# A change to a kernel

A Trainium2 kernel in raw Bass. Each change is traced through the code before it is run; then its result is given, and at the end why.

## The inputs

From the reference program:

~~~python
D_MODEL = 2048
BATCH = 1
SEQ = 256
DEPTH = 1
HEAD_DIM = 64
N_FOX_HEADS = 16
N_DIL_HEADS = 16
FOX_WIDTH = N_FOX_HEADS * HEAD_DIM
DIL_WIDTH = N_DIL_HEADS * HEAD_DIM
MIX_WIDTH = FOX_WIDTH + DIL_WIDTH
ROPE_THETA = 500000.0
ROPE_DIM = HEAD_DIM // 4
DILATED_PAIRS = ((128, 1), (512, 4), (2048, 16))
Q_BLOCK = 128
PEER_HEADS = 8
PEER_N_KEYS = 128
PEER_N_EXPERTS = PEER_N_KEYS * PEER_N_KEYS
PEER_KEY_DIM = 256
PEER_HALF = PEER_KEY_DIM // 2
PEER_TOPK = 16
PEER_TOKEN_BLOCK = 128
RMS_EPS = 1e-6
IN_COLS = 3 * FOX_WIDTH + N_FOX_HEADS + 3 * DIL_WIDTH
MIX_WIDTH_2 = D_MODEL
SWA_WIDTH = 3 * MIX_WIDTH_2 // 8
SWA_HEADS = SWA_WIDTH // HEAD_DIM
SWA_KV_HEADS = SWA_HEADS // 3
SWA_GROUP = SWA_HEADS // SWA_KV_HEADS
WINDOW = 128
SWA_BLOCK = 128
REL_BUCKETS = 32
REL_MAX_DIST = 128
GLA_WIDTH = 3 * MIX_WIDTH_2 // 8
GLA_HEADS = 4
GLA_DV = GLA_WIDTH // GLA_HEADS
GLA_DK = GLA_DV // 2
GLA_LOWRANK = 16
GLA_CHUNK = 64
GATE_NORMALIZER = 16.0
GATE_LOG_MIN = -1.0
def setup_inputs(seed=0):
    out = dict(first_inputs(seed))
    for name, value in second_inputs(seed + 1).items():
        if name != "x":
            out[name + "_2"] = value
    return out
def setup_inputs(seed=0):
    import zlib
    import numpy as np
    out = dict(_drawn_inputs(seed))
    spreads = {}
    factors = {'fox_out_gain': 4.153,
     'dil_out_gain': 3.711,
     'ffn_norm_gain': 22.267,
     'swa_sinks_2': 8.0,
     'gla_gate_b_2': 3.729,
     'gla_norm_2': 10.525,
     'sb_out_norm_2': 8.475,
     'swa_out_norm_2': 4.149,
     'norm_mlp_2': 2.997}
    for name, (base, spread) in spreads.items():
        noise = np.random.default_rng([zlib.crc32(name.encode()), seed]).standard_normal(out[name].shape)
        drawn = base * np.exp(spread * noise) if base else spread * noise
        out[name] = __import__('jax').numpy.asarray(drawn.astype(out[name].dtype))
    for name, factor in factors.items():
        out[name] = (out[name] * factor).astype(out[name].dtype)
    return out
~~~

## The kernel

This version passes the check below. Parts that the changes do not touch are left out, as marked.

~~~python
from contextlib import ExitStack
import numpy as np
import concourse.bass as bass
from concourse import mybir
ALU = mybir.AluOpType
ACT = mybir.ActivationFunctionType
F32 = mybir.dt.float32
F32R = mybir.dt.float32r
BF16 = mybir.dt.bfloat16
U32 = mybir.dt.uint32
AX = mybir.AxisListType.X
P = 128
S = 256
NT = S // P
D = 2048
KT = D // P
HD = 64
EPS = 1e-6
NEG = -1e30
SUB = 8
RING = 4
WIDE = 512
IN1 = 6160
# ... lines 24 to 30 stand in the diff
PH, TOPK, NKEY = 8, 16, 128
HALF_J = 64
N1, NB1 = 440, 14
N2, NB2 = 428, 12
PEER_ROUNDS, MLP_ROUNDS = 8, 4
C_IDENT, C_IOTA = 0, 128
K_UTRI, K_ONES, K_SUF, K_GTRI, K_GBLK, K_COS, K_SIN, K_HALF, K_MASK, K_COUNT, K_STRICT = (
# ... lines 38 to 83 left out
def build(nc, a, out):
    ctx = ExitStack()
    with ctx:
        def sb(name, shape, dt=F32, stack=ctx):
            return stack.enter_context(nc.sbuf_tensor(name, shape, dt))
        def sem(name):
            return ctx.enter_context(nc.semaphore(name))
# ... lines 91 to 96 left out
        back = sb("back", [P, NT, WIDE])
        stats = sb("stats", [P, 4, 16])
        big = sb("big", [P, 18464])
        proj1 = big[:, 0:NT * IN1].rearrange("p (t n) -> p t n", t=NT)
# ... lines 101 to 106 stand in the diff
        skT = big[:, 8192:10240].rearrange("p (g n) -> p g n", g=16)
        sc = big[:, 10240:14336].rearrange("p (t g n) -> p t g n", t=NT, g=16)
        cand = big[:, 14336:16384]
        top_v = big[:, 0:512].rearrange("p (t g k) -> p t g k", t=NT, g=16)
        top_i = big[:, 512:1024].rearrange("p (t g k) -> p t g k", t=NT, g=16)
        top_f = big[:, 1024:1536].rearrange("p (t g k) -> p t g k", t=NT, g=16)
        best_v = big[:, 1536:1792].rearrange("p (t g k) -> p t g k", t=NT, g=PH)
# ... lines 114 to 137 left out
        with ExitStack() as part:
# ... lines 139 to 144 left out
            c_rest = sb("c_rest", [16, S], F32, part)
            c_mid = sb("c_mid", [16, S], BF16, part)
# ... lines 147 to 156 stand in the diff
            mask_b = sb("mask_b", [P, 3 * P], BF16, part)
            fbias = sb("fbias", [P, 16], F32, part)
# ... lines 159 to 162 left out
            gw = sb("gw", [33, 384], F32, part)
            blT = sb("blT", [33, S], F32, part)
            k_end = sb("k_end", [P, NT, 2, 384], F32, part)
            with ExitStack() as fox:
# ... lines 167 to 176 stand in the diff
            sbz = sb("sbz", [P, 4, 3 * P], F32, part)
            sbt = sb("sbt", [P, 4, 3 * P], F32, part)
            sbb = sb("sbb", [P, 4, 3 * P], F32, part)
            sb1 = sb("sb1", [P, 4, 3 * P], F32, part)
        ps = ctx.enter_context(nc.psum_tensor("ps", [P, 8, 512], F32))
        ps_flat = ps[:].rearrange("p b n -> p (b n)")
        rel_rows = nc.dram_tensor("rel_rows", (SWA_H, P, TW + 1), F32, kind="Internal").ap()
        hid_rows = nc.dram_tensor("hid_rows", (4 * PEER_ROUNDS, P, NT * WIDE), F32, kind="Internal").ap()
        ident = fix[:, C_IDENT:C_IDENT + P]
        iota = fix[:, C_IOTA:C_IOTA + P]
        def KC(at, n=P):
            return kc[:, at:at + n]
        raw_loaded = [sem(f"raw_loaded{i}") for i in range(RING)]
        hi_made, lo_made, chunk_used = sem("hi_made"), sem("lo_made"), sem("chunk_used")
        copied_out, added_out = sem("copied_out"), sem("added_out")
        hid_turned, hid_full = sem("hid_turned"), sem("hid_full")
        hid_hi, hid_lo = sem("hid_hi"), sem("hid_lo")
        spilled, reloaded = sem("spilled"), sem("reloaded")
        fix_loaded, kc_loaded, x_loaded = sem("fix_loaded"), sem("kc_loaded"), sem("x_loaded")
        gain_loaded, small_loaded, stats_set = sem("gain_loaded"), sem("small_loaded"), sem("stats_set")
        rows_stored, bias_loaded = sem("rows_stored"), sem("bias_loaded")
        squared, var_made, rooted, normed = sem("squared"), sem("var_made"), sem("rooted"), sem("normed")
        x_turned, x_hi_made, x_lo_made = sem("x_turned"), sem("x_hi_made"), sem("x_lo_made")
        qk_turned, qk_copied, scored = sem("qk_turned"), sem("qk_copied"), sem("scored")
        max_made, exp_made, counted = sem("max_made"), sem("exp_made"), sem("counted")
        p_turned, p_copied, pv_made, head_out = sem("p_turned"), sem("p_copied"), sem("pv_made"), sem("head_out")
        gate_abs, gate_soft, gate_log = sem("gate_abs"), sem("gate_soft"), sem("gate_log")
        cum_made, cum_copied, roped = sem("cum_made"), sem("cum_copied"), sem("roped")
        pick_made, c_split = sem("pick_made"), sem("c_split")
        act_step, dve_step, pool_step = sem("act_step"), sem("dve_step"), sem("pool_step")
        masks_made, rel_ready, rel_made, row_copied = sem("masks_made"), sem("rel_ready"), sem("rel_made"), sem("row_copied")
        pq_turned, pq_copied, sc_made, sc_copied = sem("pq_turned"), sem("pq_copied"), sem("sc_made"), sem("sc_copied")
        gate_diff, gate_exp, chosen_made = sem("gate_diff"), sem("gate_exp"), sem("chosen_made")
        ch_turned, ch_copied = sem("ch_turned"), sem("ch_copied")
        one1_made, is2_made, one2_made, g_summed, g_copied = sem("one1_made"), sem("is2_made"), sem("one2_made"), sem("g_summed"), sem("g_copied")
        bl_turned, bl_copied, gpre_made = sem("bl_turned"), sem("bl_copied"), sem("gpre_made")
        gla_abs, gla_soft, gla_log = sem("gla_abs"), sem("gla_soft"), sem("gla_log")
        gla_sum, gla_exp, gla_ops = sem("gla_sum"), sem("gla_exp"), sem("gla_ops")
        gla_dec, gla_decexp = sem("gla_dec"), sem("gla_decexp")
        gt_made, gt_copied, gs_made, gs_masked = sem("gt_made"), sem("gt_copied"), sem("gs_made"), sem("gs_masked")
# ... lines 217 to 222 stand in the diff
        blocks = acts = adds = 0
        for name, nb, kind in (("in1", NB1, "act"), ("out1", 4, "add"), ("query", 4, "act"),
                               ("peer", 8 * PEER_ROUNDS, "both"),
                               ("in2", NB2, "act"), ("out2", 4, "add"), ("mlp", 8 * MLP_ROUNDS, "both")):
            sections[name] = (blocks, acts, adds, nb)
            blocks += nb
            acts += {"act": nb, "add": 0, "both": nb // 2}[kind]
            adds += {"act": 0, "add": nb, "both": nb // 2}[kind]
        all_blocks, all_acts, all_adds = blocks, acts, adds
        def after(name):
            b, x, y, nb = sections[name]
            kind = {"in1": (1, 0), "query": (1, 0), "in2": (1, 0), "out1": (0, 1), "out2": (0, 1)}.get(name, (.5, .5))
# ... lines 235 to 250 stand in the diff
        def static(v):
            return isinstance(v, int)
        whole = [(0, D)]
        mix1_segs = [(0, 1024), (1024, 1024)]
        mix2_segs = [(0, 768)] + [(768 + GLA_V * i, GLA_V) for i in range(GLA_H)] + [(1536, 512)]
        norms = [(h, mix, whole), (mix, mix, mix1_segs), (h, mix, whole), (h, h, whole),
                 (h, mix, whole), (mix, mix, mix2_segs), (h, mix, whole), (h, h, whole)]
        block = ctx.enter_context(nc.Block())
        @block.sync
        def _(sp):
# ... lines 261 to 266 left out
            def gemm(name, w):
                b0, _, _, nb = sections[name]
                def blk(b, parity):
                    for c in range(SUB):
                        load(b0 + b, c, w[b, c])
                over_blocks(sp, nb, blk)
# ... lines 273 to 309 left out
        def _(pool):
            steps = [0]
            def step(ins):
                steps[0] += 1
                ins.then_inc(pool_step, 1)
                pool.wait_ge(pool_step, steps[0])
# ... lines 316 to 335 left out
            for half in range(2):
                base = 32 * half
                def batch(n, slot, half=half, base=base):
                    pool.wait_ge(is2_made, base + n + 1)
                    at = bass.ds(8 * n, 8)
# ... lines 341 to 391 left out
        def _(act):
            steps = [0]
            def step(ins):
                steps[0] += 1
                ins.then_inc(act_step, 1)
                act.wait_ge(act_step, steps[0])
            def norm(k):
# ... lines 399 to 407 left out
                if k == 5:
                    act.wait_ge(head_out, FOX_H + DIL_H + SWA_H + SB_H)
                    act.wait_ge(go_copied, GLA_H * NT)
# ... lines 411 to 418 left out
            def turn_hi(k):
                for g in range(8):
                    act.wait_ge(x_turned, 8 * k + g + 1)
                    act.activation(x_hi[:, 2 * g:2 * g + 2, :].rearrange("p k s -> p (k s)"), ps[:, 4 + g % 2, :],
                                   ACT.Copy).then_inc(x_hi_made, 1)
            def drain(B, parity, n, dst):
                act.wait_ge(chunk_used, SUB * (B + 1))
# ... lines 426 to 432 stand in the diff
                def blk(b, parity):
                    for c in range(SUB):
# ... lines 435 to 441 stand in the diff
                b0 = sections[name][0]
                def one(r):
                    for i in range(8):
                        B = b0 + 8 * r + i
                        for c in range(SUB):
                            if c == 3 and 1 <= i <= 4:
                                act.wait_ge(chunk_used, SUB * B)
# ... lines 449 to 453 left out
                                last.then_inc(copied_out, 1)
# ... lines 455 to 474 left out
            def exp_head(i, sink=None):
# ... lines 476 to 479 left out
                src, scale = (ps[:, 4 + i % 2], HD ** -0.5) if sink is None else (biased[:, i % 2], 1.0)
                act.activation(prob[:, i % 2, 0:P], src[:, 0:P], ACT.Exp, bias=s[:, 1, 0:1],
                               scale=scale, accum_out=s[:, 2, 0:1])
                last = act.activation(prob[:, i % 2, P:3 * P], src[:, P:3 * P], ACT.Exp, bias=s[:, 1, 1:2],
                                      scale=scale, accum_out=s[:, 2, 1:2])
# ... lines 485 to 518 left out
            b0, c0, _, _ = sections["peer"]
# ... lines 520 to 569 left out
            def beside(base, half):
                def extra(pos):
                    pos += base
                    if half == 0 and pos == 12:
                        reload(0)
                    if half == 0 and pos == 56:
                        act.wait_ge(gate_diff, 1)
                        act.activation(big[:, 1536:1792], big[:, 1536:1792], ACT.Exp).then_inc(gate_exp, 1)
                    if half == 0 and pos == 71:
                        act.wait_ge(ch_turned, 3)
                        for s in range(3):
                            act.activation(chosenT[:, s, :], ps[:, 4 + s // 2, S * (s % 2):S * (s % 2) + S], ACT.Copy).then_inc(ch_copied, 1)
                    for n in batches_at(half, pos - 4):
                        copy_gates(half, n)
# ... lines 584 to 594 left out
            with act.Fori(0, 2) as r:
# ... lines 596 to 598 left out
            act.wait_ge(rel_made, 1)
            act.activation(relrow[:], ps[0:SWA_H, 0, 0:TW + 1], ACT.Copy).then_inc(row_copied, 1)
# ... lines 601 to 636 stand in the diff
                    copy_qk(first + n)
                if 1 <= n <= SB_H:
                    i = n - 1
                    act.wait_ge(sb_abs, i + 1)
                    step(act.activation(sbt[:, i % 4], sbt[:, i % 4], ACT.Exp, scale=-1.0))
                    act.activation(sbt[:, i % 4], sbt[:, i % 4], ACT.Ln, bias=1.0).then_inc(sb_soft, 1)
                if 3 <= n <= SB_H + 2:
                    i = n - 3
                    act.wait_ge(sb_add, i + 1)
                    act.activation(sbw[:, i % 4], sbb[:, i % 4], ACT.Exp).then_inc(sb_exp, 1)
            norm(5)
            for t in range(NT):
                act.activation(proj2[:, t, BQ:BQ + 768], proj2[:, t, BR:BR + 768], ACT.Exp, scale=-1.0).then_inc(br_exp, 1)
            turn_hi(4)
            gemm("out2", WIDE, None)
            norm(6)
            turn_hi(5)
            rounds("mlp", 4 * PEER_ROUNDS, MLP_ROUNDS, ACT.Relu)
            norm(7)
        @block.vector
        def _(dve):
            V = nc.vector
            steps = [0]
            def step(ins):
                steps[0] += 1
                ins.then_inc(dve_step, 1)
                dve.wait_ge(dve_step, steps[0])
            gains_due = [16, 48, 64, 80, 96, 192, 208, 224]
            def norm(k):
                src, dst, segs = norms[k]
                dve.wait_ge(squared, k + 1)
                if len(segs) == 1:
                    V.tensor_scalar(stats[:, 1, :], stats[:, 0, :], 1.0 / D, EPS, ALU.mult, ALU.add).then_inc(var_made, 1)
                elif len(segs) == 2:
                    V.tensor_scalar(stats[:, 1, :], stats[:, 0, :], 1.0 / 1024, EPS, ALU.mult, ALU.add).then_inc(var_made, 1)
                else:
# ... lines 673 to 675 left out
                    V.tensor_scalar(var[:, :, 1:5], ssq[:, :, 1:5], 1.0 / GLA_V, EPS, ALU.mult, ALU.add).then_inc(var_made, 1)
# ... lines 677 to 686 left out
            def turn_lo(k):
                for g in range(8):
                    dve.wait_ge(x_hi_made, 8 * k + g + 1)
                    V.tensor_tensor(x_lo[:, 2 * g:2 * g + 2, :].rearrange("p k s -> p (k s)"), ps[:, 4 + g % 2, :],
                                    x_hi[:, 2 * g:2 * g + 2, :].rearrange("p k s -> p (k s)").bitcast(F32),
                                    ALU.subtract).then_inc(x_lo_made, 1)
            def add_block(B, parity, at):
                dve.wait_ge(chunk_used, SUB * (B + 1))
                for t in range(NT):
# ... lines 696 to 709 stand in the diff
                b0 = sections[name][0]
                def rest(r, i):
                    dve.wait_ge(hid_hi, h0 + 4 * r + i + 1)
                    pair = ps[:, 4 + 2 * (i % 2):6 + 2 * (i % 2), :].rearrange("p b n -> p (b n)")
                    V.tensor_tensor(a_lo[:, 4 * i:4 * i + 4, :].rearrange("p k s -> p (k s)"), pair,
                                    a_hi[:, 4 * i:4 * i + 4, :].rearrange("p k s -> p (k s)").bitcast(F32),
                                    ALU.subtract).then_inc(hid_lo, 1)
# ... lines 717 to 739 left out
            def max_swa(i):
# ... lines 741 to 743 left out
                s, src, dst = hs[:, i % 4], ps[:, 4 + i % 2], biased[:, i % 2]
# ... lines 745 to 883 left out
            def batch(half, n):
# ... lines 885 to 898 left out
                at = slice(8 * n, 8 * n + 8)
# ... lines 900 to 943 left out
            def beside(base, half):
                def extra(pos):
                    pos += base
                    if half == 0:
                        search(pos)
                    for n in batches_at(half, pos):
                        batch(half, n)
                    if half == 0 and pos == 124 or half == 1 and pos == 60:
                        dve.wait_ge(g_copied, 32 * half + 32)
# ... lines 953 to 963 left out
            with dve.Fori(0, 2) as r:
                phase(True, 8, r + 5, True, True, 1)
            phase(True, 8, 7, True, False, 1)
            add_block(b0 + 63, 1, 3)
# ... lines 968 to 974 stand in the diff
            dve.wait_ge(small_loaded, 16 * 7)
            dve.wait_ge(bias_loaded, 16)
            i0, i1 = FOX_H + DIL_H, FOX_H + DIL_H + SWA_H
            for n in range(i0 + 1, i1 + 3):
                if n <= i1:
                    max_swa(n - 1)
                if i0 + 2 <= n <= i1 + 1:
# ... lines 982 to 1029 stand in the diff
                    g = i1 + i
                    dve.wait_ge(scored, g + 1)
                    if i >= 4:
                        dve.wait_ge(pv_made, g - 3)
                    V.tensor_scalar(sbz[:, i % 4], ps[:, 4 + g % 2, 0:3 * P], HD ** -0.5, None, ALU.mult)
                    step(V.tensor_scalar(sbt[:, i % 4], ps[:, 4 + g % 2, 0:3 * P], -(HD ** -0.5), None, ALU.mult))
                    V.tensor_tensor(sbt[:, i % 4], sbt[:, i % 4], sbz[:, i % 4], ALU.max).then_inc(sb_abs, 1)
                if 3 <= n <= SB_H + 2:
                    i = n - 3
                    dve.wait_ge(sb_sum, i + 1)
                    V.tensor_tensor(sbb[:, i % 4], ps[:, i % 2, 0:3 * P], sbb[:, i % 4], ALU.add).then_inc(sb_add, 1)
                if 2 <= n <= SB_H + 1:
# ... lines 1042 to 1047 left out
                    V.tensor_tensor(sb1[:, i % 4, 2 * P:3 * P], sb1[:, i % 4, 2 * P:3 * P], KC(K_STRICT),
                                    ALU.mult).then_inc(sb_log, 1)
                if 4 <= n <= SB_H + 3:
# ... lines 1051 to 1053 left out
                    V.tensor_tensor(sbw[:, i % 4, 2 * P:3 * P], sbw[:, i % 4, 2 * P:3 * P], KC(K_STRICT),
                                    ALU.mult).then_inc(sb_w, 1)
                if n >= 6:
                    i = n - 6
                    g = i1 + i
                    dve.wait_ge(pv_made, g + 1)
                    for t in range(NT):
                        last = V.tensor_copy(mix[:, t, 1536 + HD * i:1536 + HD * i + HD], ps[:, 2 + g % 2, HD * t:HD * t + HD])
                    last.then_inc(head_out, 1)
            norm(5)
            for t in range(NT):
                dve.wait_ge(br_exp, t + 1)
                e, r = proj2[:, t, BQ:BQ + 768], proj2[:, t, BR:BR + 768]
                step(V.tensor_scalar(e, e, 1.0, None, ALU.add))
                step(V.reciprocal(e, e))
                step(V.tensor_tensor(e, e, r, ALU.mult))
                V.tensor_tensor(mix[:, t, 768:1536], mix[:, t, 768:1536], e, ALU.mult).then_inc(mixed2, 1)
            turn_lo(4)
            gemm("out2", WIDE, True)
            norm(6)
            turn_lo(5)
            rounds("mlp", 4 * PEER_ROUNDS, MLP_ROUNDS)
            norm(7)
        @block.tensor
        def _(pe):
            mm = pe.matmul
            def turn(k, due):
                due()
                for g in range(8):
                    if g >= 2 or k > 0:
                        pe.wait_ge(x_lo_made, 8 * k + g - 1)
                    for kk in range(2):
                        for t in range(NT):
                            at = 2 * g + kk
# ... lines 1088 to 1090 left out
            def chunk(B, parity, c, n, hi, lo):
                pe.wait_ge(lo_made, SUB * B + c + 1)
                for kk in range(2):
# ... lines 1094 to 1096 left out
                    for t in range(NT):
                        o = ps[:, bank(parity, t), 0:n]
                        xh, xl = hi[:, k, t * P:t * P + P], lo[:, k, t * P:t * P + P]
                        mm(o, xh, wh, start=(k == 0), stop=False)
# ... lines 1101 to 1107 stand in the diff
                def blk(b, parity):
                    if not static(b) or b >= 2:
# ... lines 1110 to 1116 stand in the diff
                    pe.wait_ge(copied_out, acts + 4 * r + i + 1)
                    free = h0 + 4 * r + i - 1
                    if not static(free) or free > 0:
# ... lines 1120 to 1125 left out
                def one(r, first):
                    for i in range(8):
                        if i < 2 and first:
                            pe.wait_ge(copied_out, acts)
                            pe.wait_ge(added_out, adds)
                        elif 2 <= i < 6:
                            pe.wait_ge(copied_out, acts + 4 * r + i - 1)
                        else:
                            pe.wait_ge(added_out, adds + 4 * r + (i - 5 if i >= 6 else i - 1))
# ... lines 1135 to 1197 left out
            for n in range(heads + 3):
# ... lines 1199 to 1210 left out
                if n >= 3:
                    i = n - 3
                    at = FV + HD * i if i < FOX_H else DV + HD * (i - FOX_H)
# ... lines 1214 to 1219 left out
            for g in range(8):
                if g >= 2:
                    pe.wait_ge(pq_copied, g - 1)
                for kk in range(2):
                    for t in range(NT):
                        at = 2 * g + kk
# ... lines 1226 to 1238 left out
            b0, c0, d0, _ = sections["peer"]
# ... lines 1240 to 1282 left out
            def beside(base, half):
                def extra(pos):
                    pos += base
                    if half == 0 and pos == 67:
                        turn_chosen()
                    for n in batches_at(half, pos + 1):
                        batch(half, n)
                    if half == 0 and pos == 122 or half == 1 and pos == 58:
                        pe.wait_ge(g_copied, 32 * half + 32)
# ... lines 1292 to 1302 left out
            with pe.Fori(0, 2) as r:
                phase(True, 8, r + 5, True, True)
            phase(True, 8, 7, True, False)
            pe.wait_ge(rel_ready, 1)
# ... lines 1307 to 1314 stand in the diff
                if n < i1:
                    m = n - i0
                    turn_qk(n, proj2, AQ + HD * m, AK + HD * (m // SWA_G))
# ... lines 1318 to 1321 left out
                if n >= i0 + 3:
                    i = n - 3
# ... lines 1324 to 1373 stand in the diff
                    turn_qk(g, proj2, CQ + HD * n, CK + HD * n)
                if 1 <= n <= SB_H:
# ... lines 1376 to 1382 left out
                    mm(o[:, S:3 * P], k[:, P:S], q[:, P:S], start=True, stop=True).then_inc(scored, 1)
# ... lines 1384 to 1393 left out
                if 5 <= n <= SB_H + 4:
                    i = n - 5
                    at = CV + HD * i
                    pv(i1 + i, sb_w, i + 1, sbw[:, i % 4], proj2[:, 0, at:at + HD], proj2[:, 1, at:at + HD])
            turn(4, lambda: pe.wait_ge(mixed2, NT))
# ... lines 1399 to 1402 left out
def blocks_of(w, n):
    k, m = w.shape
    return w.reshape(k // 256, 2, P, m // n, n).transpose(3, 0, 2, 1, 4)
def kernel(**inputs):
    import concourse.bacc as _bacc
    from concourse.bass_utils import run_bass_kernel_spmd as _run
    w = {k: np.asarray(v) for k, v in inputs.items()}
    arrays = {
        "w_in": blocks_of(w["w_in"][0], N1),
        "w_out": blocks_of(w["w_out"][0], WIDE),
# ... lines 1413 to 1419 stand in the diff
        "peer_sub_keys": w["peer_sub_keys"][0].reshape(16, NKEY, P).transpose(2, 0, 1),
        "fix": fixed_constants(), "kc": attention_constants(), "buck": bucket_constants(),
# ... lines 1422 to 1434 left out
~~~

## The check

Each version is built for the chip and then run in the instruction-level simulator with its race detector on. The run must end, and the outputs must be finite and agree with the reference within bounds. A version can fail by a data race, a semaphore race, a deadlock, NaN or inf, wrong values, a read of memory that it has not written, or a refusal by the build. The simulator fills memory that was never written with NaN and refuses most reads of bytes that still belong to an earlier tile.

## Change 1, to the kernel above

~~~diff
--- before.py
+++ after.py
@@ -24,7 +24,7 @@
 FQ, FK, FV, FG, DQ, DK, DV = 0, 1024, 2048, 3072, 3088, 4112, 5136
 FOX_H = DIL_H = 16
 IN2 = 5136
-AQ, AK, AV, BQ, BK, BV, BR, BL, CQ, CK, CV = 0, 768, 1024, 1280, 1664, 2048, 2816, 3584, 3600, 4112, 4624
+BQ, BK, BV, BL, AQ, AK, AV, BR, CQ, CK, CV = 0, 384, 768, 1536, 1552, 2320, 2576, 2832, 3600, 4112, 4624
 SWA_H, SWA_G = 12, 3
 GLA_H, GLA_K, GLA_V, GLA_R = 4, 96, 192, 16
 SB_H = 8
@@ -101,6 +101,15 @@
         proj2 = big[:, 0:NT * IN2].rearrange("p (t n) -> p t n", t=NT)
         mix = big[:, 12320:16416].rearrange("p (t n) -> p t n", t=NT)
         gain = big[:, 16416:18464]
+        g_log = big[:, 10272:11040].rearrange("p (t n) -> p t n", t=NT)
+        q_dec = big[:, 11040:11808].rearrange("p (t n) -> p t n", t=NT)
+        qdT = big[0:GLA_K, 11808:12320].rearrange("p (a s) -> p a s", a=4)
+        state = big[0:GLA_K, 17184:17952].rearrange("p (a n) -> p a n", a=4)
+        g_tmp = mix[:, :, 1536:1536 + 384]
+        back_flat = back[:].rearrange("p t n -> p (t n)")
+        k_inv = back_flat[:, 0:768].rearrange("p (t n) -> p t n", t=NT)
+        g_sc = back_flat[:, 768:896]
+        g_dec = back_flat[0:GLA_K, 896:896 + 4 * GLA_H]
         last_gain = big[:, 0:D]
         pq = big[:, 0:4096].rearrange("p (t n) -> p t n", t=NT)
         pqT = big[:, 4096:8192].rearrange("p (g s) -> p g s", g=16)
@@ -147,10 +156,6 @@
             c_parts = sb("c_parts", [80, 2, S], BF16, part)
             rope = sb("rope", [P, 4, 32, 8], F32, part)
             biased = sb("biased", [P, 2, 3 * P], F32, part)
-            g_log = sb("g_log", [P, NT, 384], F32, part)
-            g_tmp = sb("g_tmp", [P, 384], F32, part)
-            q_dec = sb("q_dec", [P, NT, 384], F32, part)
-            k_inv = sb("k_inv", [P, NT, 384], F32, part)
         with ExitStack() as part:
             sb("beside_x", [P, 2 * KT * S], F32, part)
             kc = sb("kc", [P, K_COLS], F32, part)
@@ -167,10 +172,6 @@
                 pick = sb("pick", [80, FOX_H, S], BF16, fox)
             with ExitStack() as swa:
                 bias_t = sb("bias_t", [P, SWA_H, S], F32, swa)
-            g_dec = sb("g_dec", [GLA_K, 4], F32, part)
-            qdT = sb("qdT", [GLA_K, 4, P], F32, part)
-            state = sb("state", [GLA_K, 4, GLA_V], F32, part)
-            g_sc = sb("g_sc", [P, P], F32, part)
             sbw = sb("sbw", [P, 4, 3 * P], F32, part)
         with ExitStack() as part:
             sb("beside_qk", [P, 1024], F32, part)
@@ -217,6 +218,7 @@
         gd_made, state_made, go_made, go_copied = sem("gd_made"), sem("state_made"), sem("go_made"), sem("go_copied")
         sb_abs, sb_soft, sb_log, sb_sum = sem("sb_abs"), sem("sb_soft"), sem("sb_log"), sem("sb_sum")
         sb_add, sb_exp, sb_w = sem("sb_add"), sem("sb_exp"), sem("sb_w")
+        qdT_cleared = sem("qdT_cleared")
         br_exp, mixed2 = sem("br_exp"), sem("mixed2")
         out_stored = sem("out_stored")
         sections = {}
@@ -235,16 +237,19 @@
             return b + nb, x + int(nb * kind[0]), y + int(nb * kind[1])
         def bank(parity, t):
             return 2 * parity + t
-        def over_blocks(eng, nb, block):
-            block(0, 0)
-            block(1, 1)
-            if nb == 4:
-                block(2, 0)
-                block(3, 1)
-            else:
-                with eng.Fori(0, nb // 2 - 1) as i:
-                    block(2 * i + 2, 0)
-                    block(2 * i + 3, 1)
+        def over_blocks(eng, nb, block, peeled=2):
+            peeled = 4 if nb == 4 else peeled
+            for b in range(peeled):
+                block(b, b % 2)
+            if nb > peeled:
+                with eng.Fori(0, (nb - peeled) // 2) as i:
+                    block(2 * i + peeled, 0)
+                    block(2 * i + peeled + 1, 1)
+        GLA_PEELED = 8
+        GLA_STEPS = GLA_H * NT
+        def gla_step(pos, at):
+            n, odd = divmod(pos - at, 2)
+            return n if not odd and 0 <= n < GLA_STEPS else -1
         GATES_AT = {0: 74, 1: 4}
         def batches_at(half, pos):
             return [m for m in range(32) if GATES_AT[half] + 3 * m // 2 == pos]
@@ -426,7 +431,7 @@
                 for t in range(NT):
                     last = act.activation(dst(t), ps[:, bank(parity, t), 0:n], ACT.Copy)
                 last.then_inc(copied_out, 1)
-            def gemm(name, n, dst):
+            def gemm(name, n, dst, peeled=2, extra=None):
                 b0, _, _, nb = sections[name]
                 def place(b):
                     return lambda t: dst[:, t, bass.ds(b * n, n)]
@@ -435,7 +440,9 @@
                         if c == 3 and dst is not None and not (static(b) and b == 0):
                             drain(b0 + b - 1, 1 - parity, n, place(b - 1))
                         split_hi(act, b0 + b, c, n)
-                over_blocks(act, nb, blk)
+                        if extra and static(b) and b >= 4:
+                            extra(SUB * (b - 4) + c)
+                over_blocks(act, nb, blk, peeled)
                 if dst is not None:
                     drain(b0 + nb - 1, 1, n, place(nb - 1))
             def rounds(name, h0, count, func):
@@ -601,36 +608,45 @@
             act.wait_ge(row_copied, 1)
             norm(4)
             turn_hi(3)
-            gemm("in2", N2, proj2)
+            def gla(pos):
+                if pos == 6:
+                    act.wait_ge(bl_turned, 1)
+                    act.wait_ge(pool_step, 3)
+                    act.activation(blT[0:GLA_R, :], ps[0:GLA_R, 4, 0:S], ACT.Copy).then_inc(bl_copied, 1)
+                if pos == 8:
+                    act.wait_ge(gla_abs, 1)
+                    step(act.activation(k_inv, g_log, ACT.Exp, scale=-1.0))
+                    act.activation(q_dec, k_inv, ACT.Ln, bias=1.0).then_inc(gla_soft, 1)
+                if pos == 10:
+                    act.wait_ge(gla_sum, 1)
+                    act.activation(g_tmp, ps[:, 4:6, 0:384], ACT.Copy)
+                    act.activation(q_dec, ps[:, 4:6, 0:384], ACT.Exp)
+                    act.activation(k_inv, ps[:, 4:6, 0:384], ACT.Exp, scale=-1.0).then_inc(gla_exp, 1)
+                if pos == 12:
+                    act.wait_ge(gla_ops, 1)
+                    act.activation(k_end[:, :, 1], k_end[:, :, 0], ACT.Exp).then_inc(gla_exp, 1)
+                if pos == 14:
+                    act.wait_ge(gla_dec, 1)
+                    act.activation(g_dec, ps[0:GLA_K, 4, 0:4 * GLA_H], ACT.Exp).then_inc(gla_decexp, 1)
+                n = gla_step(pos, 15)
+                if n >= 0:
+                    act.wait_ge(gt_made, n + 1)
+                    if n:
+                        act.wait_ge(go_made, n)
+                    act.activation(qdT[:, 2:4, :].rearrange("p a s -> p (a s)"), ps[0:GLA_K, 4, 0:S], ACT.Copy).then_inc(gt_copied, 1)
+                n = gla_step(pos, 17)
+                if n >= 0:
+                    hh, t = divmod(n, NT)
+                    act.wait_ge(go_made, n + 1)
+                    act.activation(mix[:, t, 768 + GLA_V * hh:768 + GLA_V * (hh + 1)], ps[:, 7, 0:GLA_V],
+                                   ACT.Copy).then_inc(go_copied, 1)
+            gemm("in2", N2, proj2, GLA_PEELED, gla)
             for n in range(FOX_H + DIL_H, FOX_H + DIL_H + SWA_H + 1):
                 if n < FOX_H + DIL_H + SWA_H:
                     copy_qk(n)
                 if n > FOX_H + DIL_H:
                     i = n - 1 - FOX_H - DIL_H
                     exp_head(n - 1, sinks[:, i:i + 1])
-            act.wait_ge(bl_turned, 1)
-            act.wait_ge(pool_step, 3)
-            act.activation(blT[0:GLA_R, :], ps[0:GLA_R, 0, 0:S], ACT.Copy).then_inc(bl_copied, 1)
-            for t in range(NT):
-                act.wait_ge(gla_abs, t + 1)
-                step(act.activation(k_inv[:, t], g_log[:, t], ACT.Exp, scale=-1.0))
-                act.activation(q_dec[:, t], k_inv[:, t], ACT.Ln, bias=1.0).then_inc(gla_soft, 1)
-            for t in range(NT):
-                act.wait_ge(gla_sum, t + 1)
-                act.activation(q_dec[:, t], ps[:, 0, 0:384], ACT.Exp)
-                act.activation(k_inv[:, t], ps[:, 0, 0:384], ACT.Exp, scale=-1.0).then_inc(gla_exp, 1)
-                act.wait_ge(gla_ops, 2 * t + 1)
-                act.activation(k_end[:, t, 1], k_end[:, t, 0], ACT.Exp).then_inc(gla_exp, 1)
-            for hh in range(GLA_H):
-                act.wait_ge(gla_dec, hh + 1)
-                act.activation(g_dec[:], ps[0:GLA_K, 0, 0:4], ACT.Exp).then_inc(gla_decexp, 1)
-                for t in range(NT):
-                    n = NT * hh + t
-                    act.wait_ge(gt_made, n + 1)
-                    act.activation(qdT[:, 2:4, :].rearrange("p a s -> p (a s)"), ps[0:GLA_K, 1, 0:S], ACT.Copy).then_inc(gt_copied, 1)
-                    act.wait_ge(go_made, n + 1)
-                    act.activation(mix[:, t, 768 + GLA_V * hh:768 + GLA_V * (hh + 1)], ps[:, 4, 0:GLA_V],
-                                   ACT.Copy).then_inc(go_copied, 1)
             first = FOX_H + DIL_H + SWA_H
             for n in range(SB_H + 4):
                 if n < SB_H:
@@ -696,14 +712,16 @@
                     last = V.tensor_tensor(h[:, t, at * WIDE:(at + 1) * WIDE], ps[:, bank(parity, t), :],
                                            h[:, t, at * WIDE:(at + 1) * WIDE], ALU.add)
                 last.then_inc(added_out, 1)
-            def gemm(name, n, adds):
+            def gemm(name, n, adds, peeled=2, extra=None):
                 b0, _, _, nb = sections[name]
                 def blk(b, parity):
                     for c in range(SUB):
                         if c == 3 and adds and b > 0:
                             add_block(b0 + b - 1, 1 - parity, b - 1)
                         split_lo(dve, b0 + b, c, n)
-                over_blocks(dve, nb, blk)
+                        if extra and static(b) and b >= 4:
+                            extra(SUB * (b - 4) + c)
+                over_blocks(dve, nb, blk, peeled)
                 if adds:
                     add_block(b0 + nb - 1, 1, nb - 1)
             def rounds(name, h0, count):
@@ -968,7 +986,55 @@
             norm(3)
             norm(4)
             turn_lo(3)
-            gemm("in2", N2, False)
+            def gla(pos):
+                if pos == 5:
+                    dve.wait_ge(bl_turned, 1)
+                    dve.wait_ge(kc_loaded, 32)
+                    V.memset(qdT[:, 0:2, :], 0.0).then_inc(qdT_cleared, 1)
+                if pos == 7:
+                    dve.wait_ge(gpre_made, 1)
+                    step(V.tensor_scalar(g_log, ps[:, 5:7, 0:384], -1.0, None, ALU.mult))
+                    V.tensor_tensor(g_log, ps[:, 5:7, 0:384], g_log, ALU.max).then_inc(gla_abs, 1)
+                if pos == 9:
+                    dve.wait_ge(gla_soft, 1)
+                    step(V.scalar_tensor_tensor(out=g_tmp, in0=ps[:, 5:7, 0:384], scalar=0.0, in1=q_dec,
+                                                op0=ALU.min, op1=ALU.subtract))
+                    V.tensor_scalar(g_log, g_tmp, 1.0 / 16.0, -1.0, ALU.mult, ALU.max).then_inc(gla_log, 1)
+                if pos == 11:
+                    dve.wait_ge(gla_exp, 1)
+                    V.tensor_tensor(k_end[:, :, 0], ps[:, 6:8, 0:384], g_tmp, ALU.subtract).then_inc(gla_ops, 1)
+                    V.scalar_tensor_tensor(out=q_dec, in0=q_dec, scalar=GLA_K ** -0.5, in1=proj2[:, :, BQ:BQ + 384],
+                                           op0=ALU.mult, op1=ALU.mult)
+                    V.tensor_tensor(k_inv, k_inv, proj2[:, :, BK:BK + 384], ALU.mult).then_inc(gla_ops, 1)
+                if pos == 13:
+                    dve.wait_ge(gla_exp, 2)
+                    step(V.tensor_tensor(g_tmp, k_end[:, :, 1], proj2[:, :, BK:BK + 384], ALU.mult))
+                    V.tensor_scalar(k_end[:, :, 0], g_tmp, KC(K_HALF, 1), None, ALU.mult)
+                    V.tensor_scalar(k_end[:, :, 1], g_tmp, KC(K_HALF + 1, 1), None, ALU.mult).then_inc(gla_ops, 1)
+                n = gla_step(pos, 15)
+                if n >= 0:
+                    hh, t = divmod(n, NT)
+                    if n == 0:
+                        dve.wait_ge(gla_decexp, 1)
+                        dve.wait_ge(qdT_cleared, 1)
+                    dve.wait_ge(gt_copied, n + 1)
+                    V.tensor_copy(qdT[:, 0, 0:64], qdT[:, 2, 0:64])
+                    V.tensor_copy(qdT[:, 1, 64:128], qdT[:, 2, 64:128])
+                    dve.wait_ge(gd_made, n + 1)
+                    if t == 0:
+                        step(V.tensor_copy(state[:, 1], ps[0:GLA_K, 6, 0:GLA_V]))
+                        V.scalar_tensor_tensor(out=state[:, 2], in0=state[:, 1], scalar=g_dec[:, 4 * hh + 1:4 * hh + 2],
+                                               in1=ps[0:GLA_K, 6, GLA_V:2 * GLA_V], op0=ALU.mult,
+                                               op1=ALU.add).then_inc(state_made, 1)
+                    else:
+                        V.scalar_tensor_tensor(out=state[:, 3], in0=state[:, 2], scalar=g_dec[:, 4 * hh + 2:4 * hh + 3],
+                                               in1=ps[0:GLA_K, 6, 0:GLA_V], op0=ALU.mult,
+                                               op1=ALU.add).then_inc(state_made, 1)
+                n = gla_step(pos, 16)
+                if n >= 0:
+                    dve.wait_ge(gs_made, n + 1)
+                    V.tensor_tensor(g_sc, ps[:, 5, 0:P], KC(K_GTRI), ALU.mult).then_inc(gs_masked, 1)
+            gemm("in2", N2, False, GLA_PEELED, gla)
             dve.wait_ge(copied_out, after("in2")[1])
             dve.wait_ge(kc_loaded, 32)
             V.tensor_copy(mask_b[:], KC(K_MASK, 3 * P)).then_inc(masks_made, 1)
@@ -982,48 +1048,6 @@
                     copy_p(n - 2)
                 if n >= i0 + 3:
                     out_head(n - 3, HD * (n - 3 - i0), True)
-            for t in range(NT):
-                dve.wait_ge(gpre_made, t + 1)
-                step(V.tensor_copy(q_dec[:, t], ps[:, 1 + t, 0:384]))
-                step(V.tensor_scalar(g_log[:, t], q_dec[:, t], -1.0, None, ALU.mult))
-                V.tensor_tensor(g_log[:, t], g_log[:, t], q_dec[:, t], ALU.max).then_inc(gla_abs, 1)
-                dve.wait_ge(gla_soft, t + 1)
-                step(V.scalar_tensor_tensor(out=g_tmp[:], in0=ps[:, 1 + t, 0:384], scalar=0.0, in1=q_dec[:, t],
-                                            op0=ALU.min, op1=ALU.subtract))
-                V.tensor_scalar(g_log[:, t], g_tmp[:], 1.0 / 16.0, -1.0, ALU.mult, ALU.max).then_inc(gla_log, 1)
-            for t in range(NT):
-                dve.wait_ge(gla_exp, 2 * t + 1)
-                step(V.tensor_copy(g_tmp[:], ps[:, 1, 0:384]))
-                V.tensor_tensor(k_end[:, t, 0], g_tmp[:], ps[:, 0, 0:384], ALU.subtract).then_inc(gla_ops, 1)
-                step(V.scalar_tensor_tensor(out=q_dec[:, t], in0=q_dec[:, t], scalar=GLA_K ** -0.5,
-                                            in1=proj2[:, t, BQ:BQ + 384], op0=ALU.mult, op1=ALU.mult))
-                step(V.tensor_tensor(k_inv[:, t], k_inv[:, t], proj2[:, t, BK:BK + 384], ALU.mult))
-                dve.wait_ge(gla_exp, 2 * t + 2)
-                step(V.tensor_tensor(g_tmp[:], k_end[:, t, 1], proj2[:, t, BK:BK + 384], ALU.mult))
-                step(V.tensor_scalar(k_end[:, t, 0], g_tmp[:], KC(K_HALF, 1), None, ALU.mult))
-                V.tensor_scalar(k_end[:, t, 1], g_tmp[:], KC(K_HALF + 1, 1), None, ALU.mult).then_inc(gla_ops, 1)
-            for hh in range(GLA_H):
-                dve.wait_ge(gla_decexp, hh + 1)
-                if hh == 0:
-                    step(V.memset(qdT[:, 0:2, :], 0.0))
-                for t in range(NT):
-                    n = NT * hh + t
-                    dve.wait_ge(gt_copied, n + 1)
-                    V.tensor_copy(qdT[:, 0, 0:64], qdT[:, 2, 0:64])
-                    V.tensor_copy(qdT[:, 1, 64:128], qdT[:, 2, 64:128])
-                    dve.wait_ge(gs_made, n + 1)
-                    V.tensor_tensor(g_sc[:], ps[:, 2, 0:P], KC(K_GTRI), ALU.mult).then_inc(gs_masked, 1)
-                    dve.wait_ge(gd_made, n + 1)
-                    if t == 0:
-                        step(V.tensor_copy(state[:, 1], ps[0:GLA_K, 3, 0:GLA_V]))
-                        V.scalar_tensor_tensor(out=state[:, 2], in0=state[:, 1], scalar=g_dec[:, 1:2],
-                                               in1=ps[0:GLA_K, 3, GLA_V:2 * GLA_V], op0=ALU.mult,
-                                               op1=ALU.add).then_inc(state_made, 1)
-                    else:
-                        V.scalar_tensor_tensor(out=state[:, 3], in0=state[:, 2], scalar=g_dec[:, 2:3],
-                                               in1=ps[0:GLA_K, 3, 0:GLA_V], op0=ALU.mult,
-                                               op1=ALU.add).then_inc(state_made, 1)
-                    dve.wait_ge(go_made, n + 1)
             for n in range(1, SB_H + 6):
                 if n <= SB_H:
                     i = n - 1
@@ -1101,7 +1125,7 @@
                         mm(o, xh, wl, start=False, stop=False)
                         last = mm(o, xl, wh, start=False, stop=(k == KT - 1))
                 last.then_inc(chunk_used, 1)
-            def gemm(name, k, n, kind):
+            def gemm(name, k, n, kind, peeled=2, extra=None):
                 b0, acts, adds, nb = sections[name]
                 pe.wait_ge(x_lo_made, 8 * k + 8)
                 sem_, base = (copied_out, acts) if kind == "act" else (added_out, adds)
@@ -1110,7 +1134,9 @@
                         pe.wait_ge(sem_, base + b - 1)
                     for c in range(SUB):
                         chunk(b0 + b, parity, c, n, x_hi, x_lo)
-                over_blocks(pe, nb, blk)
+                        if extra and static(b) and b >= 4:
+                            extra(SUB * (b - 4) + c)
+                over_blocks(pe, nb, blk, peeled)
             def rounds(name, h0, count):
                 b0, acts, adds, _ = sections[name]
                 def turn_hidden(r, i):
@@ -1307,8 +1333,68 @@
             pe.wait_ge(small_loaded, 16 * 7)
             mm(ps[0:SWA_H, 0, 0:TW + 1], rel[:], buck[:], start=True, stop=True).then_inc(rel_made, 1)
             turn(3, lambda: pe.wait_ge(normed, NT * 5))
-            gemm("in2", 3, N2, "act")
+            def gla(pos):
+                if pos == 3:
+                    pe.wait_ge(copied_out, sections["in2"][1] + 4)
+                    for t in range(NT):
+                        last = pe.transpose(ps[0:GLA_R, 4, t * P:t * P + P], proj2[:, t, BL:BL + GLA_R], ident)
+                    last.then_inc(bl_turned, 1)
+                if pos == 4:
+                    pe.wait_ge(bl_copied, 1)
+                    pe.wait_ge(pool_step, 3)
+                    for t in range(NT):
+                        last = mm(ps[:, 5 + t, 0:384], blT[:, t * P:t * P + P], gw[:], start=True, stop=True)
+                    last.then_inc(gpre_made, 1)
+                if pos == 7:
+                    pe.wait_ge(gla_log, 1)
+                    for t in range(NT):
+                        mm(ps[:, 4 + t, 0:384], KC(K_GTRI), g_log[:, t], start=True, stop=True)
+                        last = mm(ps[:, 6 + t, 0:384], KC(K_GBLK), g_log[:, t], start=True, stop=True)
+                    last.then_inc(gla_sum, 1)
+                if pos == 11:
+                    pe.wait_ge(gla_exp, 1)
+                    for hh in range(GLA_H):
+                        for t in range(NT):
+                            at = 4 * hh + 2 * t
+                            last = mm(ps[0:GLA_K, 4, at:at + 2], g_log[:, t, GLA_K * hh:GLA_K * (hh + 1)], KC(K_HALF, 2),
+                                      start=True, stop=True)
+                    last.then_inc(gla_dec, 1)
+                n = gla_step(pos, 14)
+                if n >= 0:
+                    hh, t = divmod(n, NT)
+                    pe.wait_ge(gs_masked, n + 1)
+                    pe.wait_ge(state_made, n + 1)
+                    if n:
+                        pe.wait_ge(go_copied, n)
+                    o = ps[:, 7, 0:GLA_V]
+                    mm(o, g_sc, proj2[:, t, BV + GLA_V * hh:BV + GLA_V * (hh + 1)], start=True, stop=False)
+                    if t:
+                        mm(o, qdT[:, 0, :], state[:, 2], start=False, stop=False)
+                    mm(o, qdT[:, 1, :], state[:, 1 if t == 0 else 3], start=False, stop=True).then_inc(go_made, 1)
+                n = gla_step(pos, 12)
+                if n >= 0:
+                    hh, t = divmod(n, NT)
+                    c0 = GLA_K * hh
+                    if n == 0:
+                        pe.wait_ge(gla_ops, 3)
+                        pe.wait_ge(gla_decexp, 1)
+                    pe.transpose(ps[0:GLA_K, 4, 0:P], q_dec[:, t, c0:c0 + GLA_K], ident)
+                    pe.transpose(ps[0:GLA_K, 4, P:S], k_inv[:, t, c0:c0 + GLA_K], ident).then_inc(gt_made, 1)
+                    if n:
+                        pe.wait_ge(state_made, n)
+                    for c in range(2):
+                        last = mm(ps[0:GLA_K, 6, GLA_V * c:GLA_V * (c + 1)], k_end[:, t, c, c0:c0 + GLA_K],
+                                  proj2[:, t, BV + GLA_V * hh:BV + GLA_V * (hh + 1)], start=True, stop=True)
+                    last.then_inc(gd_made, 1)
+                n = gla_step(pos, 13)
+                if n >= 0:
+                    pe.wait_ge(gt_copied, n + 1)
+                    if n:
+                        pe.wait_ge(gs_masked, n)
+                    mm(ps[:, 5, 0:P], qdT[:, 3, :], qdT[:, 2, :], start=True, stop=True).then_inc(gs_made, 1)
+            gemm("in2", 3, N2, "act", GLA_PEELED, gla)
             pe.wait_ge(copied_out, after("in2")[1])
+            pe.wait_ge(go_copied, GLA_STEPS)
             pe.wait_ge(masks_made, 3)
             i0, i1 = heads, heads + SWA_H
             for n in range(i0, i1 + 3):
@@ -1324,50 +1410,6 @@
                     at = AV + HD * ((i - i0) // SWA_G)
                     pv(i, p_copied, i + 1, probT[:, i % 2], proj2[:, 0, at:at + HD], proj2[:, 1, at:at + HD])
             pe.wait_ge(head_out, i1)
-            for t in range(NT):
-                last = pe.transpose(ps[0:GLA_R, 0, t * P:t * P + P], proj2[:, t, BL:BL + GLA_R], ident)
-            last.then_inc(bl_turned, 1)
-            pe.wait_ge(bl_copied, 1)
-            pe.wait_ge(pool_step, 3)
-            for t in range(NT):
-                mm(ps[:, 1 + t, 0:384], blT[:, t * P:t * P + P], gw[:], start=True, stop=True).then_inc(gpre_made, 1)
-            pe.wait_ge(gla_log, NT)
-            for t in range(NT):
-                if t:
-                    pe.wait_ge(gla_ops, 2 * t)
-                mm(ps[:, 0, 0:384], KC(K_GTRI), g_log[:, t], start=True, stop=True)
-                mm(ps[:, 1, 0:384], KC(K_GBLK), g_log[:, t], start=True, stop=True).then_inc(gla_sum, 1)
-            pe.wait_ge(gla_ops, 2 * NT)
-            for hh in range(GLA_H):
-                c0 = GLA_K * hh
-                if hh:
-                    pe.wait_ge(gla_decexp, hh)
-                for t in range(NT):
-                    last = mm(ps[0:GLA_K, 0, 2 * t:2 * t + 2], g_log[:, t, c0:c0 + GLA_K], KC(K_HALF, 2), start=True, stop=True)
-                last.then_inc(gla_dec, 1)
-                for t in range(NT):
-                    n = NT * hh + t
-                    v = proj2[:, t, BV + GLA_V * hh:BV + GLA_V * (hh + 1)]
-                    pe.transpose(ps[0:GLA_K, 1, 0:P], q_dec[:, t, c0:c0 + GLA_K], ident)
-                    pe.transpose(ps[0:GLA_K, 1, P:S], k_inv[:, t, c0:c0 + GLA_K], ident).then_inc(gt_made, 1)
-                    if n:
-                        pe.wait_ge(state_made, n)
-                    for c in range(2):
-                        last = mm(ps[0:GLA_K, 3, GLA_V * c:GLA_V * (c + 1)], k_end[:, t, c, c0:c0 + GLA_K], v, start=True, stop=True)
-                    last.then_inc(gd_made, 1)
-                    pe.wait_ge(gt_copied, n + 1)
-                    mm(ps[:, 2, 0:P], qdT[:, 3, :], qdT[:, 2, :], start=True, stop=True).then_inc(gs_made, 1)
-                    pe.wait_ge(gs_masked, n + 1)
-                    pe.wait_ge(state_made, n + 1)
-                    if n:
-                        pe.wait_ge(go_copied, n)
-                    o = ps[:, 4, 0:GLA_V]
-                    mm(o, g_sc[:], v, start=True, stop=False)
-                    if t:
-                        mm(o, qdT[:, 0, :], state[:, 2], start=False, stop=False)
-                    last = mm(o, qdT[:, 1, :], state[:, 1 if t == 0 else 3], start=False, stop=True)
-                    last.then_inc(go_made, 1)
-            pe.wait_ge(go_copied, GLA_H * NT)
             for n in range(SB_H + 6):
                 g = i1 + n
                 if n < SB_H:
@@ -1413,7 +1455,8 @@
         "peer_query": blocks_of(w["peer_query"][0], WIDE),
         "peer_down": w["peer_down"][0].reshape(P, 32, 4, SUB, 2, P).transpose(1, 3, 5, 4, 2, 0).reshape(32, SUB, P, 2, WIDE),
         "peer_up": w["peer_up"][0].reshape(P, 8, SUB, 2, 4, WIDE).transpose(1, 4, 2, 0, 3, 5).reshape(32, SUB, P, 2, WIDE),
-        "w_in_2": blocks_of(w["w_in_2"][0], N2),
+        "w_in_2": blocks_of(np.concatenate([w["w_in_2"][0][:, at:end] for at, end in (
+            (1280, 2816), (3584, 3600), (0, 1280), (2816, 3584), (3600, IN2))], axis=1), N2),
         "w_out_2": blocks_of(w["w_out_2"][0], WIDE),
         "w_mlp_in_2": blocks_of(w["w_mlp_in_2"][0], WIDE),
         "w_mlp_out_2": w["w_mlp_out_2"][0].reshape(4, SUB, 2, P, 4, WIDE).transpose(0, 4, 1, 3, 2, 5).reshape(16, SUB, P, 2, WIDE),
~~~

### Trace

1. The diff, hunk by hunk.
- Column constants: B and BL move to the front of proj2, then A, BR, C.
- New views in `big`: g_log 10272:11040, q_dec 11040:11808, qdT 11808:12320, state 17184:17952 (inside gain). g_tmp is mix columns 1536:1920. k_inv, g_sc and g_dec are in `back`.
- The old tiles for these are removed, so sbw moves down. Semaphore qdT_cleared is added.
- `over_blocks` gains `peeled`; `gla_step` is added; three gemms gain `extra`.
- ACT, DVE and PE each get `gla(pos)` on banks 4 to 7, and the serial GLA sections go. PE gains `wait_ge(go_copied, 8)` before SWA.
- The host permutes w_in_2.

2. Host order. Old ranges 1280:2816 (1536 columns), 3584:3600 (16), 0:1280, 2816:3584 (768), 3600:5136 (1536). They start at 0, 1536, 1552, 2832, 3600. AK is 1552+768 = 2320 and AV is 2576. All match. `br_exp` scratch at BQ:BQ+768 still covers exactly BQ and BK, both dead by then.

3. Are the GLA columns in proj2 before use? Its last column is 1551; four blocks give 4*428 = 1712. PE at pos 3 waits `copied_out` base+4, and ACT drains block 3 at block 4, c==3, before its split. Later drains write from column 1712 on, disjoint from every GLA read. DVE's reads follow through bl_turned.

4. Views. proj2 ends at 2*5136 = 10272, and the new views run 10272 to 12320, where mix starts. `back` holds 1024: 768+128 = 896, then 16 for g_dec, ending at 912. Shapes [P,2,384] match `ps[:, 4:6, 0:384]`. mix was read by turn(3), and PE waits all x_lo_made before gemm. g_tmp (1536:1920) does not meet ACT's output at 768:1536. SB heads write there later.

5. Loop counts. in2: 8 peeled plus Fori (12-8)/2 = 2 trips of two gives 12. in1: 2+6*2 = 14. SP keeps peeled=2 and still loads 2+5*2 = 12 blocks in order. Positions run 0 to 31; the last step is ACT at 17+14 = 31, so all eight steps fit.

6. Could the interleave deadlock? PE at 4 waits for ACT at 6. ACT must split chunks 5 and 6 while PE has used chunk 4, so two split slots suffice; the split helper is left out. DVE 7 waits PE 4, ACT 8 waits DVE 7, DVE 9 waits ACT 8, PE 7 waits DVE 9: chunk 7 is already used. ACT 10 waits PE 7. DVE 11 and PE 11 wait ACT 10. ACT 12 waits DVE 11, DVE 13 waits ACT 12, ACT 14 waits PE 11. PE 12 waits gla_ops 3 (two increments at 11, one at 13) and gla_decexp 1 (ACT 14). Every lead is at most two chunks.

7. Steady steps. PE 12: transposes 0. ACT 15: gt_copied 1. PE 13: scores 0. DVE 15: state 0. DVE 16: mask 0. PE 14: output 0, needing DVE 16, lead two. ACT 17: needs go_made 1, copies operands 1, then output 0. PE 15 waits gt_copied 2 from ACT 17, lead two. Middle trip n=4: PE 22 waits DVE 24; ACT 25 waits PE 22. Last: PE 28 waits gs_masked 8 from DVE 30; ACT 31 waits go_made 8. The drains at pos 11, 19 and 27 need chunks through pos 7, 15 and 23, which PE finishes without anything more from ACT.

8. PSUM. Bank 4: PE's 16-column decay write waits gla_exp 1, after ACT's three in-order reads. Transposes n follow PE's own gt_copied n. Bank 5: scores wait gs_masked n. Bank 6: waits state_made n. Bank 7: waits go_copied n. First uses: bank 6 and 7 readers at DVE 11 finish before gla_ops 3. DVE reads banks 5:7 at 7 and 9, and PE's next writes wait gla_log. The gemm uses banks 0 to 3, so the Trainium skill's rule that a start clears bits over its own 2 KiB bank leaves its sums intact. SWA reuses banks 4 to 7 behind `pe.wait_ge(go_copied, GLA_STEPS)`.

9. SBUF reuse. qdT rows 2:4 are rewritten by ACT after go_made n. This follows PE's score reads and, through state_made, DVE's copies. DVE rewrites rows 0:1 after gt_copied n+1, which follows go_made n. g_sc is rewritten after gs_made n+1, issued after output n-1 on PE, whose matmuls complete in order. state 1 and 2 are rewritten for n=2 after gd_made 3, behind output 1.

10. Same-engine reads after writes on DVE. Does state 2, written at 15 without `step`, reach the read at 17? gd_made 2 comes from PE after it waits state_made 1, so a semaphore chain closes it. qdT memset is closed by qdT_cleared. g_log, g_tmp and state 1 use `step`. At 11 the three operations are independent.

11. Values. Decay columns are 4*hh+2t+c; DVE takes +1 for t=0 and +2 for t=1, as the former [:,1:2] and [:,2:3]. Batching t changes no formula; k_end 0 is sum minus cumulative, with g_tmp copied from banks 4:5.

12. Is state free inside gain? norm(4) reads gain on DVE before gla. mix2 gains put the GLA gain at 768:1536, which is exactly 17184:17952. SP's placement of those six loads is left out. If they follow SP's in2 loads, the last raw chunks need a ring slot freed by chunk 91, well after pos 31 (chunk 63), and state is dead. If they precede in2, they collide. The printed lines do not decide.

13. Likewise kc_loaded 32 and pool_step 3 are now needed at pos 5 and 4; their producers are left out. kc, gw, blT and k_end sit beside x, not over x_hi and x_lo. The GLA tiles formerly over x or bias_t are exactly those moved.

14. Removed waits. SB begins behind `pe.wait_ge(head_out, i1)`, and DVE reaches it after out_head of the last SWA head. sbw now overlays bias_t, whose DVE reads precede sb_abs. norm(5) on ACT keeps go_copied 8.

15. Weighing. The printed protocol closes at every wait, with a lead of two chunks. The riskiest new access is state inside gain, with no printed line that closes it; behind it are the early kc and pool waits. No printed line shows a failure, so the forecast is a pass, with doubt on those unseen loads.

Verdict before the run: it passes the check (chance of passing: 68 in 100).

### Result

The version failed with a data race.

~~~text
RaceCondition: Single-core race (core 0)
WRITE(big) without proper synchronization with prior op WRITE(big) that updates gain_loaded to 144, but this WRITE only waited on gain_loaded >= 96. The prior op is SDMA packets on SWDGE queue 0 (qPoolDynamic) engines 0,1,2,3,4,5,6,7,8,9,10,11,12,13,14,15 (#24 on engine 0).
Prior Instruction I-3098 :  PL DMACopy out=[dt.float32@big_set+17376:[[18464, 128], [1, 192]]] in=[dt.float32@in_gla_norm_2_set:[[0, 128], [1, 192]]] queue=qPoolDynamic mode=Copy oob_is_err=True cce_op=AluOpType.bypass single_packet=False ant_dge_precooked=False  update:S[gain_loaded]+=16
Current Instruction I-10582 : DVE TensorCopy wait:S[gd_made]>=1 out=[dt.float32@big_set+17376:[[18464, 96], [1, 192]]] in=[dt.float32@ps_set+3072:[[4096, 96], [1, 192]]]  update:S[dve_step]++1
~~~

## Trying a fix

Step 12 found this fault. The DMA at big 17376, raising gain_loaded to 144, writes a GLA gain; DVE, having waited only for gain_loaded 96, writes `state[:, 1]` over the same 192 columns. `state` needs space outside gain: mix columns 0:768 of t=0 stay idle until SWA.

~~~diff
--- before.py
+++ after.py
@@ -105,5 +105,5 @@
         q_dec = big[:, 11040:11808].rearrange("p (t n) -> p t n", t=NT)
         qdT = big[0:GLA_K, 11808:12320].rearrange("p (a s) -> p a s", a=4)
-        state = big[0:GLA_K, 17184:17952].rearrange("p (a n) -> p a n", a=4)
+        state = big[0:GLA_K, 12320:13088].rearrange("p (a n) -> p a n", a=4)
         g_tmp = mix[:, :, 1536:1536 + 384]
         back_flat = back[:].rearrange("p t n -> p (t n)")
~~~

The new range 12320:13088 meets neither gain, g_tmp nor the GLA output at 768:1536. PE finished reading the old mix before `turn_lo(3)` ended, and SWA heads write there only behind `wait_ge(go_copied, GLA_STEPS)`, after the last read of state. No tile grows. The risk left is a second hidden race, for instance in `back` or in a later stage, which the first message could have masked. Chance of passing: 84 in 100.

The patched version passed the check.

The pass confirms that `state` in gain was the fault, and that nothing it hid fails the check; the patched version was not run on a chip. It cures the fault by separating the addresses, adding no wait and giving up no overlap or part of the change. Another place to mend would be a tile of its own, over neither x nor `bias_t`, untried here.

## Why change 1 failed

The deciding rule is the Trainium skill's: a DMA's data is known to have landed only at its full semaphore count. Before the change `state` had a tile of its own, which no gain load touched.

A chip is harmed too. A late DMA overwrites the state. An early one leaves norm(5) scaling the columns of GLA heads 1 to 3 on partitions 0 to 95 by state values, so a longer DVE wait on `gain_loaded` alone would not cure it. The wrong values themselves were not run.

The trace in hindsight. Step 12 found the right overlap, but left it open: "The printed lines do not decide." It asked only where SP issues the loads, while the message shows the Pool queue. The issuing lines are left out, yet `gains_due = [16, 48, 64, 80, 96, 192, 208, 224]` gives 96 for norm(4) and 192 for norm(5): six more loads of 16 are due before norm(5), and the message puts one of them in the bytes of `state[:, 1]`. No `gla` branch waits for `gain_loaded`, and the diff adds no wait on any loading queue, so nothing printed orders the new tenant against them.

Step 12 did say that loads ahead of in2 collide, but not how: it did not say that the state can also overwrite the gains. Step 15's "The printed protocol closes at every wait" speaks only of waits that exist, and the fault is an order that none of them makes. Its "No printed line shows a failure" can stand, since the issuing lines are left out. The false steps are step 12's "SP's placement of those six loads", since the reported load is on the Pool queue, and step 15's forecast of a pass, which did not follow from its own riskiest access having no closing line.

Step 13's doubts about `kc_loaded` and `pool_step` came to nothing: the first run reached the state copy of pos 15, which lies behind both waits, and the patched version passed.

To carry over. When scratch is placed in a buffer that a DMA prefetches into, compare the semaphore count already awaited with the count the next consumer needs. Then check both orders: the load landing on live scratch, and scratch destroying loaded data.
